# A change to a kernel

A Trainium2 kernel in Tile for eight cores. Each change is traced through the code before it is run; then its result is given, and at the end why.

## The reference

~~~python
import jax, jax.numpy as jnp
from jax import lax
import numpy as np
D_MODEL = 1024
BATCH = 1
SEQ = 1024
DEPTH = 1
N_META = 16
HEAD_DIM = 64
ATTN_HEADS = (D_MODEL // 2) // HEAD_DIM
KV_HEADS = 2
GQA_GROUP = ATTN_HEADS // KV_HEADS
ATTN_WIDTH = ATTN_HEADS * HEAD_DIM
KV_WIDTH = KV_HEADS * HEAD_DIM
LRU_WIDTH = D_MODEL // 2
LRU_BLOCKS = 8
LRU_BLOCK = LRU_WIDTH // LRU_BLOCKS
LRU_C = 8.0
CONV_WIDTH = 4
WINDOW = 128
BLOCK = 128
PAD = BLOCK - N_META
MIX_WIDTH = ATTN_WIDTH + LRU_WIDTH
IN_WIDTH = ATTN_WIDTH + 2 * KV_WIDTH + 2 * LRU_WIDTH
D_FF = 4 * D_MODEL
EPS = 1e-6
NEG = -1e30
kernel_name = "hymba_griffin_swa_sink_hybrid"
def rmsnorm(x, g):
    xf = x.astype(jnp.float32)
    y = xf * lax.rsqrt(jnp.mean(xf * xf, axis=-1, keepdims=True) + EPS)
    return (y * g.astype(jnp.float32)).astype(x.dtype)
def causal_depthwise_conv(x, w, b):
    c = x.shape[-1]
    y = lax.conv_general_dilated(
        x, w[:, None, :].astype(x.dtype), window_strides=(1,),
        padding=[(CONV_WIDTH - 1, 0)],
        dimension_numbers=("NWC", "WIO", "NWC"), feature_group_count=c)
    return y + b.astype(x.dtype)
def rg_lru(x, w_a, b_a, w_x, b_x, lam):
    bsz, t, _ = x.shape
    xb = x.reshape(bsz, t, LRU_BLOCKS, LRU_BLOCK)
    gate_r = jnp.einsum("btnc,ncd->btnd", xb, w_a).reshape(bsz, t, LRU_WIDTH) + b_a
    gate_i = jnp.einsum("btnc,ncd->btnd", xb, w_x).reshape(bsz, t, LRU_WIDTH) + b_x
    r = jax.nn.sigmoid(gate_r.astype(jnp.float32))
    i = jax.nn.sigmoid(gate_i.astype(jnp.float32))
    log_a = -LRU_C * r * jax.nn.softplus(-lam.astype(jnp.float32))
    a = jnp.exp(log_a)
    mult = jnp.sqrt(-jnp.expm1(2.0 * log_a))
    u = mult * (i * x.astype(jnp.float32))
    def combine(left, right):
        a_l, b_l = left
        a_r, b_r = right
        return a_l * a_r, a_r * b_l + b_r
    _, h = lax.associative_scan(combine, (a, u), axis=1)
    return h
def sliding_window_attention_with_sinks(q, k, v, sinks):
    bsz, t, _, _ = q.shape
    pad_cfg = ((0, 0), (PAD, 0), (0, 0), (0, 0))
    qp, kp, vp = jnp.pad(q, pad_cfg), jnp.pad(k, pad_cfg), jnp.pad(v, pad_cfg)
    tp = t + PAD
    nb = tp // BLOCK
    qb = qp.reshape(bsz, nb, BLOCK, KV_HEADS, GQA_GROUP, HEAD_DIM)
    kb = kp.reshape(bsz, nb, BLOCK, KV_HEADS, HEAD_DIM)
    vb = vp.reshape(bsz, nb, BLOCK, KV_HEADS, HEAD_DIM)
    blk_pad = ((0, 0), (1, 0), (0, 0), (0, 0), (0, 0))
    kk = jnp.concatenate([jnp.pad(kb, blk_pad)[:, :-1], kb], axis=2)
    vv = jnp.concatenate([jnp.pad(vb, blk_pad)[:, :-1], vb], axis=2)
    scale = HEAD_DIM ** -0.5
    s = jnp.einsum("bnqkgd,bnskd->bnkgqs", qb, kk,
                   preferred_element_type=jnp.float32) * scale
    blk = jnp.arange(nb)[:, None] * BLOCK
    qpos = blk + jnp.arange(BLOCK)[None, :]
    kpos = blk - BLOCK + jnp.arange(2 * BLOCK)[None, :]
    diff = qpos[:, :, None] - kpos[:, None, :]
    valid = (diff >= 0) & (diff < WINDOW) & (kpos[:, None, :] >= PAD)
    s = jnp.where(valid[None, :, None, None], s, NEG)
    sink = sinks.astype(jnp.float32).reshape(1, 1, KV_HEADS, GQA_GROUP, 1, 1)
    m = jnp.maximum(jnp.max(s, axis=-1, keepdims=True), sink)
    p = jnp.exp(s - m)
    denom = jnp.sum(p, axis=-1, keepdims=True) + jnp.exp(sink - m)
    o = jnp.einsum("bnkgqs,bnskd->bnqkgd", (p / denom).astype(v.dtype), vv)
    return o.reshape(bsz, tp, ATTN_WIDTH)[:, PAD:]
def setup_float32(seed: int = 0) -> dict:
    key = jax.random.key(0)
    ks = jax.random.split(key, 20)
    f32 = jnp.float32
    def nrm(k, shape, scale):
        return jax.random.normal(k, shape, f32) * scale
    u = jax.random.uniform(ks[10], (DEPTH, LRU_WIDTH), f32, 0.9, 0.999)
    a0 = u ** (1.0 / LRU_C)
    lru_lambda = jnp.log(a0) - jnp.log1p(-a0)
    return {
        "x": nrm(ks[0], (BATCH, SEQ, D_MODEL), 1.0),
        "meta_tokens": nrm(ks[1], (N_META, D_MODEL), 1.0),
        "g_pre_mix": 1.0 + nrm(ks[2], (DEPTH, D_MODEL), 0.05),
        "w_in": nrm(ks[3], (DEPTH, D_MODEL, IN_WIDTH), D_MODEL ** -0.5),
        "conv_w": nrm(ks[4], (DEPTH, CONV_WIDTH, LRU_WIDTH), CONV_WIDTH ** -0.5),
        "conv_b": nrm(ks[5], (DEPTH, LRU_WIDTH), 0.01),
        "w_a": nrm(ks[6], (DEPTH, LRU_BLOCKS, LRU_BLOCK, LRU_BLOCK), LRU_BLOCK ** -0.5),
        "b_a": nrm(ks[7], (DEPTH, LRU_WIDTH), 0.01),
        "w_x": nrm(ks[8], (DEPTH, LRU_BLOCKS, LRU_BLOCK, LRU_BLOCK), LRU_BLOCK ** -0.5),
        "b_x": nrm(ks[9], (DEPTH, LRU_WIDTH), 0.01),
        "lru_lambda": lru_lambda,
        "attn_sinks": nrm(ks[11], (DEPTH, ATTN_HEADS), 0.5),
        "w_out": nrm(ks[12], (DEPTH, MIX_WIDTH, D_MODEL), MIX_WIDTH ** -0.5),
        "g_post_mix": 1.0 + nrm(ks[13], (DEPTH, D_MODEL), 0.05),
        "g_pre_ffn": 1.0 + nrm(ks[14], (DEPTH, D_MODEL), 0.05),
        "w_ff1": nrm(ks[15], (DEPTH, D_MODEL, D_FF), D_MODEL ** -0.5),
        "w_ff2": nrm(ks[16], (DEPTH, D_FF, D_MODEL), D_FF ** -0.5),
        "g_post_ffn": 1.0 + nrm(ks[17], (DEPTH, D_MODEL), 0.05),
    }
def reference_float32(x, meta_tokens, g_pre_mix, w_in, conv_w, conv_b, w_a, b_a, w_x, b_x,
              lru_lambda, attn_sinks, w_out, g_post_mix, g_pre_ffn, w_ff1, w_ff2,
              g_post_ffn):
    bsz = x.shape[0]
    meta = jnp.broadcast_to(meta_tokens[None].astype(x.dtype), (bsz, N_META, D_MODEL))
    h = jnp.concatenate([meta, x], axis=1)
    t = h.shape[1]
    split_at = [ATTN_WIDTH, ATTN_WIDTH + KV_WIDTH, ATTN_WIDTH + 2 * KV_WIDTH,
                ATTN_WIDTH + 2 * KV_WIDTH + LRU_WIDTH]
    for l in range(DEPTH):
        u = rmsnorm(h, g_pre_mix[l])
        z = u @ w_in[l]
        q, k, v, xr, yr = jnp.split(z, split_at, axis=-1)
        attn = sliding_window_attention_with_sinks(
            q.reshape(bsz, t, ATTN_HEADS, HEAD_DIM),
            k.reshape(bsz, t, KV_HEADS, HEAD_DIM),
            v.reshape(bsz, t, KV_HEADS, HEAD_DIM),
            attn_sinks[l])
        xr = causal_depthwise_conv(xr, conv_w[l], conv_b[l])
        hr = rg_lru(xr, w_a[l], b_a[l], w_x[l], b_x[l], lru_lambda[l])
        rec = (jax.nn.gelu(yr.astype(jnp.float32)) * hr).astype(h.dtype)
        mix = jnp.concatenate([attn.astype(h.dtype), rec], axis=-1) @ w_out[l]
        h = h + rmsnorm(mix, g_post_mix[l])
        u = rmsnorm(h, g_pre_ffn[l])
        f = jnp.square(jax.nn.relu(u @ w_ff1[l])) @ w_ff2[l]
        h = h + rmsnorm(f, g_post_ffn[l])
    return h[:, N_META:]
_drawn_inputs = setup_float32
def setup_float32(seed=0):
    import zlib
    import numpy as np
    out = dict(_drawn_inputs(seed))
    spreads = {}
    factors = {'b_a': 33.567, 'b_x': 25.66, 'attn_sinks': 8.0}
    for name, (base, spread) in spreads.items():
        noise = np.random.default_rng([zlib.crc32(name.encode()), seed]).standard_normal(out[name].shape)
        drawn = base * np.exp(spread * noise) if base else spread * noise
        out[name] = __import__('jax').numpy.asarray(drawn.astype(out[name].dtype))
    for name, factor in factors.items():
        out[name] = (out[name] * factor).astype(out[name].dtype)
    return out
def setup_inputs():
    return {k: jnp.asarray(v).astype(jnp.bfloat16) for k, v in setup_float32(0).items()}
def reference(**inputs):
    out = reference_float32(**{k: v.astype(jnp.float32) for k, v in inputs.items()})
    return jax.tree.map(lambda v: v.astype(jnp.bfloat16), out)
~~~

## The kernel

This version passes the check below. Parts that the changes do not touch are left out, as marked.

~~~python
import concourse.bass as bass
import concourse.tile as tile
from concourse import mybir
from concourse.libnrt import (
    CoreAddress,
    get_dma_mask_from_physical,
    logical_to_physical_core_id,
)
from concourse.masks import make_identity
BF = mybir.dt.bfloat16
F32 = mybir.dt.float32
ACT = mybir.ActivationFunctionType
OP = mybir.AluOpType
AX = mybir.AxisListType
# ... lines 15 to 19 left out
N_ARMS = 512
# ... lines 21 to 27 stand in the diff
        "conv_w": (None, None, "hbm"),
        "conv_b": (None, "hbm"),
        "w_a": (None, "hbm", None, None),
        "b_a": (None, "hbm"),
# ... lines 32 to 38 left out
def _route(arm, r):
# ... lines 40 to 53 left out
def kernel(tc, ins, outs):
# ... lines 55 to 59 left out
    ):
        _body(tc, nc, ins, outs, const, work, psum)
def _body(tc, nc, ins, outs, const, work, psum):
    out = outs[0][0]
    x_in = ins["x"][0]
# ... lines 65 to 77 stand in the diff
    w_yr = const.tile([128, 8, 256], BF, name="w_yr")
    w_q = const.tile([128, 8, 256], BF, name="w_q")
    w_k = const.tile([128, 8, 128], BF, name="w_k")
# ... lines 81 to 85 left out
    before = const.tile([128, 8], F32, name="before")
# ... lines 87 to 91 left out
    vec = const.tile([20, 128], BF, name="vec")
# ... lines 93 to 111 stand in the diff
    w2 = ins["w_ff2"][0].rearrange("(k p) d -> p k d", p=128)
    nc.vector.memset(xh[0][0:112, :], 0.0)
    with tc.manual_schedule(engines={SP}):
        for arm in tc.SwitchCoreId([SP], n=N_ARMS):
            r = arm.logical % 8
            g, p = r // 2, r % 2
            for w in range(2):
# ... lines 119 to 124 left out
                if w == 0:
                    for dst, src in (
                        (vec[0:8, :], ins["g_pre_mix"][0].rearrange("(k p) -> k p", p=128)),
                        (vec[8:10, :], ins["lru_lambda"][0].rearrange("(t p) -> t p", p=128)),
                        (vec[10:18, :], ins["conv_w"][0].rearrange("w (t p) -> (w t) p", p=128)),
                        (vec[18:20, :], ins["conv_b"][0].rearrange("(t p) -> t p", p=128)),
                        (wa[:], ins["w_a"][0].rearrange("(t i) c d -> (i c) t d", i=2)),
                        (wx[:], ins["w_x"][0].rearrange("(t i) c d -> (i c) t d", i=2)),
# ... lines 133 to 142 stand in the diff
                    out=wo[:, 2 * half : 2 * half + 2, :],
                    in_=w_out[lo : lo + 256, :].rearrange("(k p) d -> p k d", p=128),
                )
        nc.sync.dma_start(out=gom[:], in_=ins["g_post_mix"][0:1, :].to_broadcast([128, 1024]))
# ... lines 147 to 150 left out
        for d in range(2):
            for c in range(0, 16, 2):
                cols = slice(d * 512, d * 512 + 512)
                pieces.append((ff2[c // 4][:, c % 4 : c % 4 + 2, cols], w2[:, c : c + 2, cols]))
        sent = []
        for dst, src in pieces:
            one = nc.sync.dma_start(out=dst, in_=src)
            if len(sent) >= DEPTH:
                tc.add_manual_dep(
                    one.ins, sent[-DEPTH].ins.name,
                    mybir.DependencyInfo(mybir.DependencyClass.Sync, mybir.DependencyReason.DATA),
                    reason="short queue",
# ... lines 163 to 177 stand in the diff
    gpmf, cbf = vf[:, 0:8], vf[:, 18:20]
    gpff = const.tile([128, 8], F32, name="gpff")
    c4 = const.tile([128, 2], F32, name="c4")
    diag = const.tile([128, 2, 4, 128], BF, name="diag")
    sinkf = const.tile([128, 4], F32, name="sinkf")
    nsink = const.tile([128, 4], F32, name="nsink")
    nmask = const.tile([128, 8], F32, name="nmask")
    nmates = const.tile([128, 8], F32, name="nmates")
    def stt(out, in0, scalar, in1, op0, op1):
        nc.vector.scalar_tensor_tensor(out=out, in0=in0, scalar=scalar, in1=in1, op0=op0, op1=op1)
    def ts(out, in0, s1, s2, op0, op1=None):
        kw = {} if op1 is None else dict(op1=op1)
        nc.vector.tensor_scalar(out=out, in0=in0, scalar1=s1, scalar2=s2, op0=op0, **kw)
    def tt(out, in0, in1, op):
        nc.vector.tensor_tensor(out=out, in0=in0, in1=in1, op=op)
    def mm(out, lhs, rhs, first, last):
        nc.tensor.matmul(out, lhs, rhs, start=first, stop=last)
# ... lines 195 to 198 left out
        for _ in range(14):
# ... lines 200 to 211 left out
        for dst, src in ((wab, wa), (wxb, wx)):
# ... lines 213 to 229 left out
        for arm in tc.SwitchCoreId([POOL], n=N_ARMS):
# ... lines 231 to 244 left out
    def ffn_params():
        vt2 = ps("vt2", 0, (128, 8), BF)
        nc.tensor.transpose(vt2[:], vec2[:], ident[0:8, 0:8])
        nc.vector.tensor_copy(gpff[:], vt2[:])
    def sumsq(eng, src, dst):
        n = src.shape[1]
        if eng is nc.scalar:
            nc.scalar.activation(j1[:, 0:n], src, ACT.Square, accum_out=dst)
        else:
            nc.vector.tensor_tensor_reduce(
                out=j2[:, 0:n], in0=src, in1=src, scale=1.0, scalar=0.0,
                op0=OP.mult, op1=OP.add, accum_out=dst,
            )
    def rstd32(a, b, name):
# ... lines 259 to 262 left out
        else:
            ts(e[:], a, b, 1024 * EPS, OP.add, OP.add)
        r = work.tile([128, n], F32, name=f"r_{name}", tag=f"r{n}", bufs=4)
        nc.gpsimd.tensor_tensor(out=r[:], in0=e[:], in1=mhalf[:, 0:n], op=OP.pow)
# ... lines 267 to 273 stand in the diff
        for i, k in enumerate(ks):
            nc.tensor.transpose(p[:, i, :], src[:, k * 128 : k * 128 + 128], ident[:])
        return p
    def scale_dve(dst, p, gain):
        n = p.shape[1]
        tt(dst, p, gain[:, 0:n].unsqueeze(2).to_broadcast([128, n, 128]), OP.mult)
    def scale_act(dst, p, gain):
        for i in range(p.shape[1]):
            nc.scalar.activation(dst[:, i, :], p[:, i, :], ACT.Copy, scale=gain[:, i : i + 1])
# ... lines 283 to 332 stand in the diff
                self.w, self.n = w, f"w{w}"
                n = self.n
                self.uta = work.tile([128, 5, 256], BF, name=f"uta_{n}", tag="uta")
                self.utb = work.tile([128, 3, 256], BF, name=f"utb_{n}", tag="utb")
            def u(self, k, lo, hi):
# ... lines 338 to 362 stand in the diff
                for t in range(2):
                    for k in range(8):
                        mm(zv[:, t, :], w_xr[:, k, t * 128 : t * 128 + 128], self.u(k, 109, 256), k == 0, k == 7)
                self.xr = self.f("xr", [128, 2, 147], BF, 2)
                nc.scalar.copy(self.xr[:], zv)
            def conv(self):
                zc = ps(f"zc_{self.n}", self.w)
                zv = zc[:, 0:288].rearrange("p (t c) -> p t c", t=2)
# ... lines 371 to 376 stand in the diff
            def gates(self):
                th = []
                for what, wb, bias in (("r", wab, ba), ("i", wxb, bx)):
                    zg = ps(f"zg{what}_{self.n}", self.w)
# ... lines 381 to 387 stand in the diff
                self.thr, self.thi = th
            def decay(self):
# ... lines 390 to 397 stand in the diff
                nc.scalar.activation(self.a[:], self.ylog[:], ACT.Exp)
            def decay2(self):
                self.a1 = self.f("a1", [128, 2, 144])
                stt(self.a1[:], self.a[:], 1.0, self.ic[:], OP.add, OP.mult)
                self.cum = self.f("cum", [128, 2, 144])
                for t in range(2):
                    nc.vector.tensor_tensor_scan(
# ... lines 405 to 414 stand in the diff
                self.hl = self.f("hl", [128, 2, 144])
                for t in range(2):
                    nc.vector.tensor_tensor_scan(
                        self.hl[:, t, :], self.a[:, t, :], u[:, t, :], 0.0, op0=OP.mult, op1=OP.add
# ... lines 419 to 422 left out
            def exchange(self):
                w = self.w
                inc = cc.remote_dma_broadcast_einops(
                    ag[w][:], self.ex[:].rearrange("p t e -> p (t e)"), remote_sem=s_ag[w],
                    repeat="R p f -> S p R f",
                )
                cc.wait_inc(s_ag[w], inc, acquire=[ag[w][:]])
            def fold(self, keep, skip, init, name):
# ... lines 431 to 439 left out
                for t in range(2):
                    nc.vector.tensor_tensor_scan(
                        st[:, t, :], am[:, :, t], hm[:, :, t],
                        0.0 if init is None else init[:, t, 7:8], op0=OP.mult, op1=OP.add,
# ... lines 444 to 460 stand in the diff
                self.gy = self.f("gy", [128, 2, 128])
                stt(self.gy[:].rearrange("p t c -> p (t c)"), self.yin[:], 1.0, self.zy_, OP.add, OP.mult)
            def gated(self):
                self.g1 = self.f("g1", [128, 2, 128])
# ... lines 465 to 494 stand in the diff
                for i in range(2):
                    s = ps(f"s{i}_{self.n}", self.w)
                    rows = slice(i * 64, i * 64 + 64)
                    for j in range(2):
                        o = s[:, j * 256 : j * 256 + 256]
# ... lines 500 to 523 stand in the diff
                tt(self.den[:], self.den[:], self.es[:], OP.add)
                rd = self.f("rd", [128, 4], bufs=2)
                nc.vector.reciprocal(out=rd[:], in_=self.den[:])
# ... lines 527 to 555 left out
            def states(self):
                h0 = self.fold(before, nmask, carry[0], f"in_{self.n}")
                self.rec = self.f("rec", [128, 2, 128], BF, 2)
                for t in range(2):
                    stt(self.rec[:, t, :], self.g2[:, t, :], h0[:, t, 7:8], self.g1[:, t, :], OP.mult, OP.add)
            def carry_on(self):
# ... lines 562 to 586 stand in the diff
                rr = rstd32(ssh[:], None, "f" + self.n)
                self.rr = rr
            def hstats2(self):
                self.r2 = const.tile([128, 1], F32, name=f"r2_{self.n}")
                ts(self.r2[:], self.rr[:], self.rr[:], 1024.0, OP.mult, OP.mult)
        class Ffn:
            def __init__(self, m):
                self.m, self.w, self.n = m, m.w, m.n
                self.act = const.tile([128, 16, 128], BF, name=f"act_{self.n}")
                self.fin = const.tile([128, 1024], BF, name=f"fin_{self.n}")
                self.z = [None] * 3
            def up(self, i):
                z = ps(f"zf{i}_{self.n}", 0, (128, 4, 128))
                for j in range(4):
                    for k in range(8):
                        mm(z[:, j, :], ff1[i][:, k, j * 128 : j * 128 + 128], self.m.ht(k), k == 0, k == 7)
                self.zf = z
            def relu2(self, i):
                rl = work.tile([128, 4, 128], F32, name=f"rl{i}_{self.n}", tag="rl")
                nc.scalar.activation(rl[:], self.zf[:], ACT.Relu)
                tt(self.act[:, i * 4 : i * 4 + 4, :], rl[:], rl[:], OP.mult)
            def down(self, i, cs=range(16)):
                lo, hi = ((0, 512), (512, 768), (768, 1024))[i]
                if cs[0] == 0:
                    self.z[i] = acc(f"z2{i}_{self.n}", hi - lo)
# ... lines 612 to 784 stand in the diff
~~~

## The check

Each version is built for the chip and then run in the instruction-level simulator with its race detector on. The run must end, and the outputs must be finite and agree with the reference within bounds. A version can fail by a data race, a semaphore race, a deadlock, NaN or inf, wrong values, a read of memory that it has not written, or a refusal by the build. The simulator fills memory that was never written with NaN and refuses most reads of bytes that still belong to an earlier tile. Tile gives a tile its slot at its first write; tiles of one tag take their slots in the order in which the code first writes them, while other ready work may be reordered; a deadlock over slots is found when the kernel is built. The race detector takes semaphore waits and drains, with what follows from them, as order. Queue order serves between TensorE's matmuls and transposes, except in the row-tile case below; on another engine it does not order a compute instruction's write after an earlier compute instruction's read, whatever the distance. It also counts as data races, when nothing orders them, two engines on one PSUM bank and 32-partition quadrant, reads included; two matmuls from different row tiles of one tiling mode into one bank and quadrant; and two Pool instructions in which different Q7 cores both read or both write the same 16 partitions, the cores being counted from each operand's start partition. A wait on an engine's compute instruction covers its earlier compute instructions. Most reads of SBUF or PSUM bytes last written under another tensor's name are refused, padding included.

## Change 1, to the kernel above

~~~diff
--- before.py
+++ after.py
@@ -21,7 +21,6 @@
 GROUP = [list(range(8))]
 NEG = -1e30
 EPS = 1e-6
-LN_QUARTER = -1.3862943611198906
 DEPTH = 4
 def input_shard_spec():
     return {
@@ -65,13 +64,15 @@
     w_in = ins["w_in"][0].rearrange("(k p) c -> p k c", p=128)
     w_out = ins["w_out"][0]
     def ps(name, w, shape=(128, 512), dtype=F32):
-        return psum.tile(list(shape), dtype, name=name, tag=f"g{w}", bufs=3 - w)
+        return psum.tile(list(shape), dtype, name=name, tag=f"g{w}", bufs=3)
     def acc(name, n=512, dtype=F32):
-        return psum.tile([128, n], dtype, name=name, tag="acc", bufs=3)
+        return psum.tile([128, n], dtype, name=name, tag="acc", bufs=2)
     ag = [const.tile([128, 8, 4], F32, name=f"ag{w}") for w in range(2)]
     mrx = [[const.tile([128, 512], BF, name=f"mrx{w}{d}") for d in range(2)] for w in range(2)]
-    frx = [[const.tile([128, 512], BF, name=f"frx{w}{d}") for d in range(2)] for w in range(2)]
-    orx = [const.tile([128, 3, 1024], BF, name=f"orx{w}") for w in range(2)]
+    frx = [
+        [const.tile([128, n], BF, name=f"frx{w}{d}") for d, n in enumerate((512, 256, 256))] for w in range(2)
+    ]
+    orx = [[const.tile([128, 3, 512], BF, name=f"orx{w}{d}") for d in range(2)] for w in range(2)]
     xo = [const.tile([128, 1024], BF, name=f"xo{w}") for w in range(2)]
     xh = [const.tile([128, 1024], BF, name=f"xh{w}") for w in range(2)]
     w_xr = const.tile([128, 8, 256], BF, name="w_xr")
@@ -93,19 +94,21 @@
     vec2 = const.tile([8, 128], BF, name="vec2")
     wa = const.tile([128, 2, 64], BF, name="wa")
     wx = const.tile([128, 2, 64], BF, name="wx")
-    ba = const.tile([1, 256], BF, name="ba")
-    bx = const.tile([1, 256], BF, name="bx")
+    ba = const.tile([128, 256], BF, name="ba")
+    bx = const.tile([128, 256], BF, name="bx")
     sink = const.tile([128, 4], BF, name="sink")
     wab = const.tile([128, 2, 128], BF, name="wab")
     wxb = const.tile([128, 2, 128], BF, name="wxb")
     gom = const.tile([128, 1024], BF, name="gom")
     gof = const.tile([128, 1024], BF, name="gof")
+    nc.vector.memset(ba[:], 0.0)
+    nc.vector.memset(bx[:], 0.0)
     nc.vector.memset(wab[:], 0.0)
     nc.vector.memset(wxb[:], 0.0)
     ld2 = nc.gpsimd.dma_start
     nc.scalar.activation(warm[:], warm[:], ACT.Softplus)
-    ld2(out=ba[:], in_=ins["b_a"][:, :])
-    ld2(out=bx[:], in_=ins["b_x"][:, :])
+    ld2(out=ba[0:1, :], in_=ins["b_a"][:, :])
+    ld2(out=bx[0:1, :], in_=ins["b_x"][:, :])
     ld2(out=sink[:], in_=ins["attn_sinks"][0:1, :].to_broadcast([128, 4]))
     ld2(out=vec2[:], in_=ins["g_pre_ffn"][0].rearrange("(k p) -> k p", p=128))
     w1 = ins["w_ff1"][0].rearrange("(k p) f -> p k f", p=128)
@@ -133,10 +136,10 @@
                     ):
                         nc.sync.dma_start(out=dst, in_=src)
                     nc.sync.dma_start(out=w_xr[:], in_=w_in[:, :, 768 + p * 256 : 1024 + p * 256])
-                    nc.sync.dma_start(out=w_k[:, :, 0:64], in_=w_in[:, :, 512 + p * 64 : 576 + p * 64])
                     nc.sync.dma_start(out=w_v[:], in_=w_in[:, :, 640 + p * 64 : 704 + p * 64])
                     nc.sync.dma_start(out=w_q[:], in_=w_in[:, :, p * 256 : 256 + p * 256])
-                    nc.sync.dma_start(out=w_yr[:], in_=w_in[:, :, 1280 + p * 256 : 1536 + p * 256])
+                    nc.sync.dma_start(out=w_k[:, :, 0:64], in_=w_in[:, :, 512 + p * 64 : 576 + p * 64])
+            nc.sync.dma_start(out=w_yr[:], in_=w_in[:, :, 1280 + p * 256 : 1536 + p * 256])
             for half in range(2):
                 lo = half * 512 + p * 256
                 nc.sync.dma_start(
@@ -163,15 +166,12 @@
                 )
             sent.append(one)
         nc.sync.dma_start(out=gof[:], in_=ins["g_post_ffn"][0:1, :].to_broadcast([128, 1024]))
-    ones = const.tile([1, 144], BF, name="ones")
+    ones = const.tile([128, 144], BF, name="ones")
     nc.vector.memset(ones[:], 1.0)
     mhalf = const.tile([128, 2], F32, name="mhalf")
     nc.vector.memset(mhalf[:], -0.5)
     zero = const.tile([128, 144], F32, name="zero")
     nc.vector.memset(zero[:], 0.0)
-    tiny = const.tile([128, 2], F32, name="tiny")
-    nc.vector.memset(tiny[:, 0:1], 1e-37)
-    nc.vector.memset(tiny[:, 1:2], LN_QUARTER)
     j1 = const.tile([128, 1024], BF, name="j1")
     j2 = const.tile([128, 1024], BF, name="j2")
     vf = const.tile([128, 20], F32, name="vf")
@@ -267,7 +267,7 @@
         return r
     def turn(src, w, name, ks):
         n = len(ks)
-        if w == 0 and n < 5:
+        if w == 0 and n < 4:
             p = acc(f"p_{name}", n * 128, BF)[:].rearrange("p (k c) -> p k c", k=n)
         else:
             p = ps(f"p_{name}", w, (128, n, 128), BF)[:]
@@ -283,50 +283,57 @@
     LO, HI = list(range(5)), list(range(5, 8))
     with tc.collective(
         replica_groups=GROUP,
-        shared_outs=[t[:] for t in (*ag, *mrx[0], *mrx[1], *frx[0], *frx[1], *orx)],
-        sems=12,
+        shared_outs=[t[:] for t in (*ag, *mrx[0], *mrx[1], *frx[0], *frx[1], *orx[0], *orx[1])],
+        sems=16,
     ) as cc, tc.manual_schedule(engines={PE, ACTE, DVE, POOL}):
-        s_ag, s_mix, s_f, s_out = (
-            cc.sems[0:2], (cc.sems[2:4], cc.sems[4:6]), (cc.sems[6:8], cc.sems[8:10]), cc.sems[10:12]
-        )
+        s_ag = cc.sems[0:2]
+        s_mix = (cc.sems[2:4], cc.sems[4:6])
+        s_f = (cc.sems[6:9], cc.sems[9:12])
+        s_out = (cc.sems[12:14], cc.sems[14:16])
         class PairNorm:
-            def __init__(self, rx, sems, gain, res, dst, name):
-                self.rx, self.sems, self.gain, self.res, self.dst, self.name = rx, sems, gain, res, dst, name
-                self.ss = work.tile([128, 2], F32, name=f"ssp_{name}", tag="ssp")
-                self.mp, self.mix, self.mg = [None] * 2, [None] * 2, [None] * 2
-            def evict(self, d, zs, scale=None):
-                mp = work.tile([128, 512], BF, name=f"mp{d}_{self.name}", tag=f"mp{d}", bufs=1)
-                for i, z in enumerate(zs):
-                    o = mp[:, i * 256 : i * 256 + z.shape[1]]
-                    if i == 0:
-                        nc.scalar.activation(o, z[:], ACT.Copy, scale=1.0 if scale is None else scale[:])
-                    elif scale is None:
-                        nc.vector.tensor_copy(o, z[:])
-                    else:
-                        ts(o, z[:], scale[:], None, OP.mult)
-                self.mp[d] = mp
-            def swap(self, d):
+            def __init__(self, widths, rx, sems, gain32, res, dst, name):
+                self.cols, lo = [], 0
+                for n in widths:
+                    self.cols.append(slice(lo, lo + n))
+                    lo += n
+                self.rx, self.sems, self.gain, self.res, self.dst, self.name = rx, sems, gain32, res, dst, name
+                k = len(widths)
+                self.ss = work.tile([128, k], F32, name=f"ssp_{name}", tag=f"ssp{k}")
+                self.mp, self.mix, self.mg = [None] * k, [None] * k, [None] * k
+            def tile(self, what, d):
+                n = self.cols[d].stop - self.cols[d].start
+                return work.tile([128, n], BF, name=f"{what}{d}_{self.name}", tag=f"{what}{d}_{n}", bufs=1)
+            def evict(self, d, z, eng, scale=None):
+                mp = self.mp[d] = self.tile("mp", d)
+                if eng is nc.scalar:
+                    nc.scalar.activation(mp[:], z[:], ACT.Copy, scale=1.0 if scale is None else scale[:])
+                elif scale is None:
+                    nc.vector.tensor_copy(mp[:], z[:])
+                else:
+                    ts(mp[:], z[:], scale[:], None, OP.mult)
+            def send(self, d):
                 for arm in tc.SwitchCoreId([POOL], n=N_ARMS):
                     cc.remote_dma(
                         self.rx[d][:], self.mp[d][:], remote_sem=self.sems[d],
                         **_route(arm, arm.logical % 8 ^ 1),
                     )
+            def wait(self, d):
                 cc.wait_inc(self.sems[d], 16, acquire=[self.rx[d][:]], expected_ns=1200)
             def add(self, d):
-                self.mix[d] = work.tile([128, 512], BF, name=f"mix{d}_{self.name}", tag=f"mix{d}", bufs=1)
+                self.mix[d] = self.tile("mix", d)
                 tt(self.mix[d][:], self.mp[d][:], self.rx[d][:], OP.add)
                 sumsq(nc.scalar, self.mix[d][:], self.ss[:, d : d + 1])
             def weigh(self, d):
-                self.mg[d] = work.tile([128, 512], BF, name=f"mg{d}_{self.name}", tag=f"mg{d}", bufs=1)
-                tt(self.mg[d][:], self.mix[d][:], self.gain[:, d * 512 : d * 512 + 512], OP.mult)
+                self.mg[d] = self.tile("mg", d)
+                tt(self.mg[d][:], self.mix[d][:], self.gain[:, self.cols[d]], OP.mult)
+            def part(self):
+                tt(self.ss[:, 1:2], self.ss[:, 0:1], self.ss[:, 1:2], OP.add)
             def rstd(self):
-                self.r = rstd32(self.ss[:, 0:1], self.ss[:, 1:2], self.name)
-            def scale32(self):
-                self.r32 = work.tile([128, 1], F32, name=f"r32_{self.name}", tag="r32")
-                ts(self.r32[:], self.r[:], 32.0, None, OP.mult)
+                k = len(self.cols)
+                self.r = rstd32(self.ss[:, k - 2 : k - 1], self.ss[:, k - 1 : k], self.name)
             def finish(self, d):
-                c = slice(d * 512, d * 512 + 512)
-                stt(self.dst[:, c], self.mg[d][:], self.r32[:], self.res[:, c], OP.mult, OP.add)
+                c = self.cols[d]
+                stt(self.dst[:, c], self.mg[d][:], self.r[:], self.res[:, c], OP.mult, OP.add)
         carry = [None]
         class Mixer:
             def __init__(self, w):
@@ -338,25 +345,34 @@
                 return self.uta[:, k, lo:hi] if k < 5 else self.utb[:, k - 5, lo:hi]
             def f(self, tag, shape, dtype=F32, bufs=1):
                 return work.tile(list(shape), dtype, name=f"{tag}_{self.n}", tag=tag, bufs=bufs)
-            def stats_dve(self):
-                self.ssx = self.f("ssx", [128, 2], bufs=2)
-                sumsq(nc.vector, xh[self.w][:], self.ssx[:, 1:2])
-            def stats_act(self):
-                sumsq(nc.scalar, xo[self.w][:], self.ssx[:, 0:1])
-            def rstd(self):
-                self.rx = rstd32(self.ssx[:], None, "x" + self.n)
-            def normed(self):
-                self.xs = []
-                for i, src in enumerate((xo[self.w], xh[self.w])):
-                    xs = self.f(f"xs{i}", [128, 1024], BF)
-                    ts(xs[:], src[:], self.rx[:, i : i + 1], 32.0, OP.mult, OP.mult)
-                    self.xs.append(xs)
-            def flip(self, i):
+            def own_stats(self):
+                self.ss = [self.f(f"ss{i}", [128, 2], bufs=2) for i in range(2)]
+                sumsq(nc.scalar, xo[self.w][:], self.ss[0][:, 0:1])
+                self.r = [None, None]
+            def own_rstd(self):
+                self.r[0] = rstd32(self.ss[0][:, 0:1], None, "o" + self.n)
+            def halo_stats(self):
+                sumsq(nc.scalar, xh[self.w][:, 0:512], self.ss[1][:, 0:1])
+                sumsq(nc.vector, xh[self.w][:, 512:1024], self.ss[1][:, 1:2])
+            def halo_rstd(self):
+                self.r[1] = rstd32(self.ss[1][:, 0:1], self.ss[1][:, 1:2], "h" + self.n)
+            def normed(self, i, eng):
+                xs = self.f(f"xs{i}", [128, 1024], BF)
+                eng.tensor_scalar(
+                    out=xs[:], in0=(xo, xh)[i][self.w][:], scalar1=self.r[i][:], scalar2=32.0,
+                    op0=OP.mult, op1=OP.mult,
+                )
+                setattr(self, f"xs{i}", xs)
+            def turn(self, i):
+                xs = getattr(self, f"xs{i}")
+                setattr(self, f"pa{i}", turn(xs, self.w, f"a{i}{self.n}", LO))
+                setattr(self, f"pb{i}", turn(xs, self.w, f"b{i}{self.n}", HI))
+            def turned_dve(self, i):
                 c = slice(128 - 128 * i, 256 - 128 * i)
-                pa = turn(self.xs[i], self.w, f"a{i}{self.n}", LO)
-                pb = turn(self.xs[i], self.w, f"b{i}{self.n}", HI)
-                scale_dve(self.uta[:, :, c], pa, gpmf)
-                scale_act(self.utb[:, :, c], pb, gpmf[:, 5:8])
+                scale_dve(self.uta[:, :, c], getattr(self, f"pa{i}"), gpmf)
+            def turned_act(self, i):
+                c = slice(128 - 128 * i, 256 - 128 * i)
+                scale_act(self.utb[:, :, c], getattr(self, f"pb{i}"), gpmf[:, 5:8])
             def zx(self):
                 self.zx_ = ps(f"zx_{self.n}", self.w)
                 zv = self.zx_[:, 0:294].rearrange("p (t c) -> p t c", t=2)
@@ -371,6 +387,9 @@
                 for t in range(2):
                     for j in range(4):
                         mm(zv[:, t, :], diag[:, t, j, :], self.xr[:, t, j : j + 144], j == 0, j == 3)
+                self.zc_ = zv
+            def conv2(self):
+                zv = self.zc_
                 self.xc = self.f("xc", [128, 2, 144], BF, 2)
                 for t in range(2):
                     ts(self.xc[:, t, :], zv[:, t, :], cbf[:, t : t + 1], None, OP.add)
@@ -381,7 +400,7 @@
                     zv = zg[:, 0:288].rearrange("p (t c) -> p t c", t=2)
                     for t in range(2):
                         mm(zv[:, t, :], wb[:, t, :], self.xc[:, t, :], True, False)
-                        mm(zv[:, t, :], bias[0:1, t * 128 : t * 128 + 128], ones[:], False, True)
+                        mm(zv[:, t, :], bias[:, t * 128 : t * 128 + 128], ones[:], False, True)
                     x = self.f(f"th{what}", [128, 2, 144])
                     nc.scalar.activation(x[:], zv, ACT.Tanh, scale=0.5)
                     th.append(x)
@@ -390,8 +409,10 @@
                 self.ylog = self.f("ylog", [128, 2, 144])
                 for t in range(2):
                     ts(self.ylog[:, t, :], self.thr[:, t, :], 1.0, c4[:, t : t + 1], OP.add, OP.mult)
+            def decay_ic(self):
                 self.ic = self.f("ic", [128, 2, 144])
                 stt(self.ic[:], self.thi[:], 1.0, self.xc[:], OP.add, OP.mult)
+            def decay_act(self):
                 self.tn = self.f("tn", [128, 2, 144])
                 nc.scalar.activation(self.tn[:], self.ylog[:], ACT.Tanh, scale=0.5)
                 self.a = self.f("a", [128, 2, 144])
@@ -405,10 +426,8 @@
                         self.cum[:, t, :], self.a[:, t, :], zero[:], 1.0, op0=OP.mult, op1=OP.add
                     )
             def root(self):
-                ln = self.f("ln", [128, 2, 144])
-                nc.scalar.activation(ln[:], self.tn[:], ACT.Ln, bias=tiny[:, 0:1], scale=-1.0)
                 self.rt = self.f("root", [128, 2, 144])
-                nc.scalar.activation(self.rt[:], ln[:], ACT.Exp, bias=tiny[:, 1:2], scale=0.5)
+                nc.scalar.activation(self.rt[:], self.tn[:], ACT.Sqrt, scale=-0.0625)
             def scan(self):
                 u = self.f("u", [128, 2, 144])
                 tt(u[:], self.rt[:], self.a1[:], OP.mult)
@@ -444,17 +463,21 @@
                     )
                 return st
             def zy(self):
-                self.zy_ = acc(f"zy_{self.n}")[:, 0:256]
+                self.zy_ = ps(f"zy_{self.n}", self.w)[:, 0:256]
                 for t in range(2):
                     for k in range(8):
                         mm(
                             self.zy_[:, t * 128 : t * 128 + 128], w_yr[:, k, t * 128 : t * 128 + 128],
                             self.u(k, 128, 256), k == 0, k == 7,
                         )
-                ysq = self.f("ysq", [128, 256])
-                nc.scalar.activation(ysq[:], self.zy_, ACT.Square, scale=(0.044715 * 0.7978845608028654) ** 0.5)
+            def ysq(self):
+                self.ysq_ = self.f("ysq", [128, 256])
+                nc.scalar.activation(
+                    self.ysq_[:], self.zy_, ACT.Square, scale=(0.044715 * 0.7978845608028654) ** 0.5
+                )
+            def yin_(self):
                 self.yin = self.f("yin", [128, 256])
-                stt(self.yin[:], ysq[:], 0.7978845608028654, self.zy_, OP.add, OP.mult)
+                stt(self.yin[:], self.ysq_[:], 0.7978845608028654, self.zy_, OP.add, OP.mult)
             def gate(self):
                 nc.scalar.activation(self.yin[:], self.yin[:], ACT.Tanh)
             def gate2(self):
@@ -465,30 +488,34 @@
                 nc.gpsimd.tensor_tensor(out=self.g1[:], in0=self.hl[:, :, 16:144], in1=self.gy[:], op=OP.mult)
                 self.g2 = self.f("g2", [128, 2, 128])
                 nc.gpsimd.tensor_tensor(out=self.g2[:], in0=self.cum[:, :, 16:144], in1=self.gy[:], op=OP.mult)
-            def zkv(self):
-                z = acc(f"zkv_{self.n}")
-                for k in range(8):
-                    mm(z[:, 0:256], w_k[:, k, :], self.u(k, 0, 256), k == 0, k == 7)
+            def zv(self):
+                z = self.zkv_ = acc(f"zkv_{self.n}")
                 for b in range(2):
                     for k in range(8):
                         mm(
                             z[:, 256 + b * 64 : 320 + b * 64], self.u(k, b * 128, b * 128 + 128), w_v[:, k, :],
                             k == 0, k == 7,
                         )
+            def zk(self):
+                for k in range(8):
+                    mm(self.zkv_[:, 0:256], w_k[:, k, :], self.u(k, 0, 256), k == 0, k == 7)
+            def kt_(self):
                 self.kt = self.f("kt", [128, 256], BF, 2)
-                nc.scalar.copy(self.kt[:], z[:, 0:256])
+                nc.vector.tensor_copy(self.kt[:], self.zkv_[:, 0:256])
+            def v_(self):
                 self.v = self.f("v", [128, 2, 64], BF, 2)
-                nc.scalar.copy(self.v[:], z[:, 256:384].rearrange("p (b d) -> p b d", b=2))
-            def zq(self):
-                z = acc(f"zq_{self.n}")
-                for t in range(2):
-                    for k in range(8):
-                        mm(
-                            z[:, t * 128 : t * 128 + 128], w_q[:, k, t * 128 : t * 128 + 128],
-                            self.u(k, 128, 256), k == 0, k == 7,
-                        )
+                nc.scalar.copy(self.v[:], self.zkv_[:, 256:384].rearrange("p (b d) -> p b d", b=2))
+            def zq(self, t):
+                if t == 0:
+                    self.zq_ = acc(f"zq_{self.n}")
+                for k in range(8):
+                    mm(
+                        self.zq_[:, t * 128 : t * 128 + 128], w_q[:, k, t * 128 : t * 128 + 128],
+                        self.u(k, 128, 256), k == 0, k == 7,
+                    )
+            def qt_(self):
                 self.qt = self.f("qt", [128, 2, 128], BF, 2)
-                nc.scalar.copy(self.qt[:], z[:, 0:256].rearrange("p (t c) -> p t c", t=2))
+                nc.scalar.copy(self.qt[:], self.zq_[:, 0:256].rearrange("p (t c) -> p t c", t=2))
             def scores(self):
                 self.rm = self.f("rm", [128, 4], bufs=2)
                 self.sc = []
@@ -500,24 +527,25 @@
                         mm(o, self.qt[rows, j, :], self.kt[rows, :], True, False)
                         mm(o, ident[:], mask[self.w][:], False, True)
                     self.sc.append(s)
-            def maxima(self):
-                for i in range(2):
-                    nc.vector.tensor_reduce(
-                        out=self.rm[:, 2 * i : 2 * i + 2], in_=self.sc[i][:].rearrange("p (j c) -> p j c", j=2),
-                        axis=AX.X, op=OP.max,
-                    )
-                self.nm = self.f("nm", [128, 4], bufs=2)
-                stt(self.nm[:], self.rm[:], -0.125, nsink[:], OP.mult, OP.min)
-                self.sm = self.f("sm", [128, 4], bufs=2)
-                tt(self.sm[:], sinkf[:], self.nm[:], OP.add)
-            def exps(self):
-                self.den = self.f("den", [128, 4], bufs=2)
-                self.pr = self.f("pr", [128, 4, 256], BF)
-                for h in range(4):
+            def maxima(self, i):
+                if i == 0:
+                    self.nm = self.f("nm", [128, 4], bufs=2)
+                    self.sm = self.f("sm", [128, 4], bufs=2)
+                    self.den = self.f("den", [128, 4], bufs=2)
+                    self.pr = self.f("pr", [128, 4, 256], BF)
+                c = slice(2 * i, 2 * i + 2)
+                nc.vector.tensor_reduce(
+                    out=self.rm[:, c], in_=self.sc[i][:].rearrange("p (j c) -> p j c", j=2), axis=AX.X, op=OP.max
+                )
+                stt(self.nm[:, c], self.rm[:, c], -0.125, nsink[:, c], OP.mult, OP.min)
+            def exps(self, i):
+                for h in range(2 * i, 2 * i + 2):
                     nc.scalar.activation(
-                        self.pr[:, h, :], self.sc[h // 2][:, h % 2 * 256 : h % 2 * 256 + 256], ACT.Exp,
+                        self.pr[:, h, :], self.sc[i][:, h % 2 * 256 : h % 2 * 256 + 256], ACT.Exp,
                         bias=self.nm[:, h : h + 1], scale=0.125, accum_out=self.den[:, h : h + 1],
                     )
+            def sink_(self):
+                tt(self.sm[:], sinkf[:], self.nm[:], OP.add)
                 self.es = self.f("es", [128, 4], bufs=2)
                 nc.scalar.activation(self.es[:], self.sm[:], ACT.Exp)
             def probs(self):
@@ -562,25 +590,24 @@
                 carry[0] = self.fold(mates, nmates, None, "all")
             def project(self, part):
                 if part == 0:
-                    self.zm = [acc(f"zm{i}_{self.n}", n) for i, n in enumerate((512, 256, 256))]
+                    self.zm = [acc(f"zm{i}_{self.n}") for i in range(2)]
                 src = self.rec if part else self.cat
-                for z, lo, hi in zip(self.zm, (0, 512, 768), (512, 768, 1024)):
+                for z, lo, hi in zip(self.zm, (0, 512), (512, 1024)):
                     for c in range(2):
                         mm(z[:], src[:, c, :], wo[:, 2 * part + c, lo:hi], part == 0 and c == 0, part == 1 and c == 1)
             def norm(self):
                 w = self.w
                 self.h = const.tile([128, 1024], BF, name=f"h_{self.n}")
-                self.pn = PairNorm(mrx[w], s_mix[w], gom, xo[w], self.h, "m" + self.n)
-                self.hta = const.tile([128, 5, 128], BF, name=f"hta_{self.n}")
-                self.htb = const.tile([128, 3, 128], BF, name=f"htb_{self.n}")
+                self.pn = PairNorm((512, 512), mrx[w], s_mix[w], gom, xo[w], self.h, "m" + self.n)
+                self.hta = const.tile([128, 4, 128], BF, name=f"hta_{self.n}")
+                self.htb = const.tile([128, 4, 128], BF, name=f"htb_{self.n}")
             def hflip(self):
                 pa = turn(self.h, self.w, f"ha{self.n}", [0, 1, 2, 3])
                 pb = turn(self.h, self.w, f"hb{self.n}", [4, 5, 6, 7])
-                scale_dve(self.hta[:, 0:4, :], pa, gpff)
-                scale_dve(self.hta[:, 4:5, :], pb[:, 0:1, :], gpff[:, 4:5])
-                scale_act(self.htb[:], pb[:, 1:4, :], gpff[:, 5:8])
+                scale_act(self.hta[:], pa, gpff)
+                scale_dve(self.htb[:], pb, gpff[:, 4:8])
             def ht(self, k):
-                return self.hta[:, k, :] if k < 5 else self.htb[:, k - 5, :]
+                return self.hta[:, k, :] if k < 4 else self.htb[:, k - 4, :]
             def hstats(self):
                 ssh = self.f("ssh", [128, 1], bufs=2)
                 sumsq(nc.scalar, self.h[:], ssh[:])
@@ -612,173 +639,232 @@
                 for c in cs:
                     mm(self.z[i][:], self.act[:, c, :], ff2[c // 4][:, c % 4, lo:hi], c == 0, c == 15)
             def norm(self):
-                self.pn = PairNorm(frx[self.w], s_f[self.w], gof, self.m.h, self.fin, "e" + self.n)
-            def deliver(self):
-                w, fin = self.w, self.fin
+                self.pn = PairNorm((512, 256, 256), frx[self.w], s_f[self.w], gof, self.m.h, self.fin, "e" + self.n)
+            def deliver(self, d):
+                w, fin, rx, sem = self.w, self.fin, orx[self.w][d], s_out[self.w][d]
+                c = slice(d * 512, d * 512 + 512)
                 for arm in tc.SwitchCoreId([POOL, SP], n=N_ARMS):
                     r_ = arm.logical % 8
                     g, p = r_ // 2, r_ % 2
                     if r_ == 0:
-                        nc.sync.dma_start(out=out[w * 512 : w * 512 + 128, :], in_=fin[:])
+                        nc.sync.dma_start(out=out[w * 512 : w * 512 + 128, c], in_=fin[:, c])
                         total = sum(_n_engines(arm, s, 0) for s in range(2, 8))
-                        cc.wait_inc(s_out[w], total, acquire=[orx[w][:]])
+                        cc.wait_inc(sem, total, acquire=[rx[:]])
                         nc.sync.dma_start(
-                            out=out[w * 512 + 128 : w * 512 + 512, :].rearrange("(g p) d -> p g d", p=128),
-                            in_=orx[w][:],
+                            out=out[w * 512 + 128 : w * 512 + 512, c].rearrange("(g p) d -> p g d", p=128),
+                            in_=rx[:],
                         )
                     elif g:
                         rows = slice(p * 64, p * 64 + 64)
-                        cc.remote_dma(
-                            orx[w][rows, g - 1, :], fin[rows, :], remote_sem=s_out[w], **_route(arm, 0)
-                        )
+                        cc.remote_dma(rx[rows, g - 1, :], fin[rows, c], remote_sem=sem, **_route(arm, 0))
         A, B = Mixer(0), Mixer(1)
-        A.stats_dve()
-        A.stats_act()
-        A.rstd()
+        def gain32(g):
+            nc.gpsimd.tensor_scalar(out=g[:], in0=g[:], scalar1=32.0, scalar2=None, op0=OP.mult)
+        A.own_stats()
+        A.own_rstd()
+        A.halo_stats()
+        A.halo_rstd()
+        A.normed(0, nc.vector)
         vec_params()
+        A.normed(1, nc.vector)
         conv_params(0, nc.gpsimd)
-        build_masks()
-        A.normed()
-        A.flip(0)
-        A.flip(1)
+        A.turn(0)
+        A.turn(1)
+        for i in range(2):
+            A.turned_dve(i)
+            A.turned_act(i)
         conv_params(1, nc.vector)
         gate_params()
+        build_masks()
         A.zx()
-        A.zkv()
+        A.zv()
         A.conv()
-        A.zq()
+        B.own_stats()
+        A.conv2()
+        B.halo_stats()
+        A.zq(0)
         A.gates()
+        A.zk()
+        A.zq(1)
+        B.own_rstd()
+        B.halo_rstd()
+        B.normed(0, nc.gpsimd)
+        B.normed(1, nc.gpsimd)
+        A.decay()
+        A.decay_ic()
+        A.decay_act()
+        A.kt_()
+        A.qt_()
+        A.v_()
+        A.root()
         late_params()
         A.zy()
         A.scores()
-        A.decay()
-        A.gate()
         A.decay2()
-        A.gate2()
-        A.maxima()
-        A.root()
+        A.maxima(0)
+        A.ysq()
+        B.turn(0)
+        B.turn(1)
         A.scan()
         A.exchange()
+        A.yin_()
+        A.gate()
+        A.maxima(1)
+        A.gate2()
         A.gated()
-        B.stats_dve()
-        A.exps()
-        B.stats_act()
+        gain32(gom)
+        A.exps(0)
+        A.exps(1)
+        A.sink_()
+        B.turned_dve(0)
+        B.turned_dve(1)
+        B.turned_act(0)
         A.probs()
         A.turned()
-        B.rstd()
-        B.normed()
+        B.turned_act(1)
         A.attend()
-        ffn_params()
         A.project(0)
         A.states()
         A.project(1)
         A.norm()
-        A.pn.evict(0, A.zm[0:1])
-        A.pn.evict(1, A.zm[1:3])
-        A.pn.swap(0)
-        A.pn.swap(1)
-        B.flip(0)
-        B.flip(1)
+        A.pn.evict(0, A.zm[0], nc.scalar)
+        A.pn.evict(1, A.zm[1], nc.vector)
+        A.pn.send(0)
+        A.pn.send(1)
+        A.pn.wait(0)
+        A.pn.wait(1)
+        ffn_params()
         B.zx()
+        B.zv()
+        B.conv()
         A.pn.add(0)
+        A.pn.add(1)
+        B.conv2()
+        B.zq(0)
         A.pn.weigh(0)
-        A.pn.add(1)
         A.pn.rstd()
         A.pn.weigh(1)
-        B.zkv()
-        B.conv()
-        A.pn.scale32()
+        B.gates()
+        B.zk()
+        B.zq(1)
         A.pn.finish(0)
         A.pn.finish(1)
         A.hflip()
-        A.carry_on()
-        B.zq()
+        B.kt_()
+        B.decay()
+        B.decay_ic()
+        B.qt_()
+        B.v_()
+        B.zy()
         FA = Ffn(A)
         FA.up(0)
-        B.gates()
-        FA.relu2(0)
-        A.hstats()
-        A.hstats2()
-        B.zy()
+        B.decay_act()
+        B.root()
+        B.decay2()
         B.scores()
-        B.decay()
-        B.gate()
+        B.ysq()
         FA.up(1)
-        B.decay2()
-        B.gate2()
-        B.maxima()
-        B.root()
         B.scan()
         B.exchange()
+        B.yin_()
+        FA.relu2(0)
+        B.gate()
+        B.maxima(0)
+        B.maxima(1)
+        B.gate2()
         B.gated()
+        A.carry_on()
+        B.exps(0)
+        B.exps(1)
+        B.sink_()
         FA.relu2(1)
-        B.exps()
         B.probs()
         FA.up(2)
-        FA.relu2(2)
         B.turned()
         FA.up(3)
         B.attend()
+        FA.relu2(2)
+        A.hstats()
+        A.hstats2()
+        gain32(gof)
         FA.relu2(3)
         B.project(0)
         B.states()
         B.project(1)
         B.norm()
-        B.pn.evict(0, B.zm[0:1])
-        B.pn.evict(1, B.zm[1:3])
-        B.pn.swap(0)
-        B.pn.swap(1)
+        B.pn.evict(0, B.zm[0], nc.scalar)
+        B.pn.evict(1, B.zm[1], nc.vector)
+        B.pn.send(0)
+        B.pn.send(1)
+        B.pn.wait(0)
+        B.pn.wait(1)
         FA.down(0)
         B.pn.add(0)
         B.pn.weigh(0)
         B.pn.add(1)
         B.pn.rstd()
         B.pn.weigh(1)
-        B.pn.scale32()
         B.pn.finish(0)
         B.pn.finish(1)
         FA.norm()
-        FA.pn.evict(0, FA.z[0:1], A.r2)
-        FA.pn.swap(0)
+        FA.pn.evict(0, FA.z[0], nc.scalar, A.r2)
+        FA.pn.send(0)
+        FA.pn.wait(0)
         B.hflip()
         FA.down(1)
-        FA.down(2)
         B.hstats()
         B.hstats2()
-        FA.pn.evict(1, FA.z[1:3], A.r2)
-        FA.pn.swap(1)
+        FA.pn.add(0)
+        FA.pn.weigh(0)
+        FA.pn.evict(1, FA.z[1], nc.scalar, A.r2)
+        FA.pn.send(1)
+        FA.pn.wait(1)
+        FA.down(2)
+        FA.pn.evict(2, FA.z[2], nc.scalar, A.r2)
+        FA.pn.send(2)
+        FA.pn.wait(2)
         FB = Ffn(B)
         FB.up(0)
-        FA.pn.add(0)
-        FA.pn.weigh(0)
+        FA.pn.add(1)
+        FA.pn.part()
+        FA.pn.weigh(1)
         FB.relu2(0)
         FB.up(1)
-        FA.pn.add(1)
+        FA.pn.add(2)
         FA.pn.rstd()
-        FA.pn.weigh(1)
-        FA.pn.scale32()
-        FA.pn.finish(0)
-        FA.pn.finish(1)
-        FA.deliver()
+        FA.pn.weigh(2)
         FB.relu2(1)
+        for d in range(3):
+            FA.pn.finish(d)
+        FA.deliver(0)
+        FA.deliver(1)
         FB.up(2)
         FB.relu2(2)
         FB.up(3)
         FB.relu2(3)
         FB.down(0)
         FB.norm()
-        FB.pn.evict(0, FB.z[0:1], B.r2)
-        FB.pn.swap(0)
+        FB.pn.evict(0, FB.z[0], nc.scalar, B.r2)
+        FB.pn.send(0)
+        FB.pn.wait(0)
         FB.pn.add(0)
         FB.pn.weigh(0)
         FB.down(1)
+        FB.pn.evict(1, FB.z[1], nc.scalar, B.r2)
+        FB.pn.send(1)
+        FB.pn.wait(1)
+        FB.pn.add(1)
+        FB.pn.part()
+        FB.pn.weigh(1)
         FB.down(2)
-        FB.pn.evict(1, FB.z[1:3], B.r2)
-        FB.pn.swap(1)
-        FB.pn.add(1)
+        FB.pn.evict(2, FB.z[2], nc.scalar, B.r2)
+        FB.pn.send(2)
+        FB.pn.wait(2)
+        FB.pn.add(2)
         FB.pn.rstd()
-        FB.pn.weigh(1)
-        FB.pn.scale32()
+        FB.pn.weigh(2)
         FB.pn.finish(0)
+        FB.deliver(0)
         FB.pn.finish(1)
-        FB.deliver()
+        FB.pn.finish(2)
+        FB.deliver(1)
~~~

### Trace

1. Hunks in order.
   - `LN_QUARTER` goes.
   - PSUM tags: `g0` and `g1` get 3 slots each, `acc` gets 2; `frx` and `orx` are split.
   - `ba`, `bx` and `ones` grow to 128 rows.
   - The `w_k` and `w_yr` loads move; `tiny` goes.
   - `turn` sends only n < 4 to `acc`; sems go from 12 to 16.
   - `PairNorm` takes widths, with separate send and wait.
   - Mixer methods are split; `root` uses Sqrt; `zy` moves to `g{w}`; `zm` becomes two tiles; `hta`/`htb` become 4+4.
   - `deliver(d)` sends halves; the call order at the end is rewritten.

2. PSUM slots. Before: 3 + 2 + 3 = 8 banks. After: 3 + 3 + 2 = 8 banks. The Trainium skill gives 8 banks of 2 KiB per partition. A [128,512] F32 tile is 2048 bytes, one bank, and the two `zm` tiles are that size. The count fits.

3. Does `acc` with two slots jam? Printed first writes run: A's `pb0`, `pb1`, `zkv`, `zq`, `zm0`, `zm1`, then B's `zkv`, `zq`, `zm0`, `zm1`, then FA's z0, z1, z2, then FB's z0, z1, z2. `zkv` takes the slot of `pb0`, read by `A.turned_act(0)` earlier in the code. `zm0` and `zm1` need `zkv`, released by `kt_` and `v_`, and `zq`, released by `qt_`, all earlier. FA's z2 needs z0, evicted by `FA.pn.evict(0, ...)` before `FA.down(2)`. What `turned` and `attend` take is left out.

4. Does `g1` jam at `B.turn(0)`, `B.turn(1)`? With w = 1 each call takes two tiles, so four tiles meet three slots. `pb1` waits for `pa0`, which is read by `B.turned_dve(0)`, later in the code on VectorE. The VectorE work before that read is `scan`, `yin_`, `maxima(1)`, `gate2` and the first line of `sink_`. Its PE inputs are `zy` and `scores`, both issued before `B.turn`. TensorE stalls while VectorE runs on, so the printed lines hold no cycle. The stall delays `A.turned`, which also comes after `B.turned_dve`.

5. `g1` afterwards, up to `B.scores`: `pa0`, `pb0`, `pa1`, `pb1`, `zx`, `zc`, `zgr`, `zgi`, `zy`, `s0`, `s1`. `s0` takes the slot of `zgr`, read by the Tanh in `gates`; `s1` takes that of `zgi`. Both reads come earlier in the code.

6. Bias matmul: `bias[:, t * 128 ...]` against 128 rows of `ones`. Rows 1 to 127 of `ba` are written by `nc.vector.memset(ba[:], 0.0)` and row 0 by the load, so the sum is the bias alone. Nothing unwritten is read.

7. `root`: was exp(0.5·ln(1e-37 − tn) + ln(1/4)), which is sqrt(−tn)/4. Now it is Sqrt(−0.0625·tn), the same number. Is the argument negative? `a` is exp of `ylog` and must be a decay, so `ylog` ≤ 0 and tn ≤ 0; the lines that fill `c4` are left out. On that reading there is no NaN.

8. `zv` before `zk` in one bank: `zk` starts a group with start=True after the `zv` groups at columns 256 to 383 have closed. The Trainium skill says that such a matmul clears written-bits over the bank, not data, so the V columns stay.

9. Gain: `gain32(gom)` multiplies by 32 in place on Pool, from SBUF, exactly in bf16, before `A.pn.weigh`; `finish` then uses `r` alone. `gain32(gof)` precedes `FA.pn.weigh(0)`. `B.normed(.., nc.gpsimd)` also has only SBUF operands. Legal.

10. Sems: `s_mix` 2–5 after `s_ag` 0–1, `s_f` 6–11, `s_out` 12–15: 16 in all, one per chunk and window. Each `send` is followed by its own `wait` for 16. `part` folds ss0 into ss1, and `rstd` then adds columns 1 and 2, giving the sum of all three. The moved `w_yr` load sits after the w loop, once per arm.

11. Now the FFN calls in the new order. `up` ends with `self.zf = z`, and `relu2(i)` reads `self.zf[:]`. There is one attribute, not indexed by i. Does every `relu2(i)` still follow `up(i)` with no other `up` between? The old sequence was `FA.up(0)`, `FA.relu2(0)`, `FA.up(1)`, `FA.relu2(1)`, `FA.up(2)`, `FA.relu2(2)`, `FA.up(3)`, `FA.relu2(3)`: yes.

12. The new sequence for FA, other calls dropped: `FA.up(0)`, `FA.up(1)`, `FA.relu2(0)`, `FA.relu2(1)`, `FA.up(2)`, `FA.up(3)`, `FA.relu2(2)`, `FA.relu2(3)`. By hand:
   - After `up(0)`, `zf` is `zf0`; after `up(1)`, `zf` is `zf1`.
   - `relu2(0)` reads `zf1` into `act[:, 0:4, :]`.
   - `relu2(1)` reads `zf1` again into `act[:, 4:8, :]`.
   - After `up(3)`, `zf` is `zf3`; `relu2(2)` puts it into `act[:, 8:12, :]` and `relu2(3)` puts it into `act[:, 12:16, :]`.

   `zf0` and `zf2` are never read. No line between rebinds the name: `hstats` and `gain32` touch other tensors.

13. Could `zf1` be released between its two reads? Its accessors include both activations, so it lives through `relu2(1)`. It was written in full over 4 × 128 columns by the matmuls of `up(1)`. No race, stale read or NaN follows. `zf0`, never read, needs only its writers to end, so its slot frees.

14. The effect: `down` multiplies `act[:, c, :]` by `ff2[c // 4][:, c % 4, lo:hi]`. For c = 0 it pairs hidden rows of block 1 with the `w_ff2` rows of block 0; for c = 5 the pair is right; for c = 8 it pairs block 3 with block 2's weights. Half of the 16 terms use unrelated activations. The sum is then normalised to unit rms and added to h, so window A's rows are off by an amount of order one. The partner exchange adds the other core's equally wrong half.

15. FB for comparison: `FB.up(0)`, `FB.relu2(0)`, `FB.up(1)`, `FB.relu2(1)`, and so on, each read before the next `up`. Window B's FFN is right; A's faults do not reach `carry_on`, which uses the recurrence states.

16. `deliver(0)` and `deliver(1)` come after all three `FA.pn.finish(d)`. For FB, `deliver(0)` follows `finish(0)`, which covers columns 0 to 511, exactly the sent slice. Closed.

17. Weighing: the four-tile `g1` queue is the only deadlock candidate and has no printed cycle. The misdirected `self.zf` is fixed in Python while the kernel is traced, so it holds on every schedule. The forecast is a run that ends cleanly with finite but wrong rows for window A.

Verdict before the run: it gives wrong values (chance of passing: 3 in 100).

### Result

The version gave wrong values.

~~~text
AssertionError: relative error 3.717636e-01 > 2e-2
assert 0.37176360396003527 < 0.02
~~~

## Trying a fix

Steps 11 and 12 found it: window A's `relu2(0)` and `relu2(2)` read the wrong `self.zf`. Step 14's wrong terms give the finite relative error 3.717636e-01 against 2e-2. The repair must keep one handle per block, which preserves the change's interleaved call order.

~~~diff
--- before.py
+++ after.py
@@ -623,4 +623,5 @@
                 self.fin = const.tile([128, 1024], BF, name=f"fin_{self.n}")
                 self.z = [None] * 3
+                self.zf = [None] * 4
             def up(self, i):
                 z = ps(f"zf{i}_{self.n}", 0, (128, 4, 128))
@@ -628,8 +629,8 @@
                     for k in range(8):
                         mm(z[:, j, :], ff1[i][:, k, j * 128 : j * 128 + 128], self.m.ht(k), k == 0, k == 7)
-                self.zf = z
+                self.zf[i] = z
             def relu2(self, i):
                 rl = work.tile([128, 4, 128], F32, name=f"rl{i}_{self.n}", tag="rl")
-                nc.scalar.activation(rl[:], self.zf[:], ACT.Relu)
+                nc.scalar.activation(rl[:], self.zf[i][:], ACT.Relu)
                 tt(self.act[:, i * 4 : i * 4 + 4, :], rl[:], rl[:], OP.mult)
             def down(self, i, cs=range(16)):
~~~

Each `relu2(i)` now reads the tile of its own `up(i)`, so `down` pairs matching blocks. The new risk is that `zf0` and `zf1` live together, as do `zf2` and `zf3`. Tag `g0` has three slots, and `relu2(0)` comes before `FA.up(2)` and `FA.up(3)`, so no slot waits on a later read. PSUM stays at 8 banks. A numerical fault in another part could still have been hidden, but none shows in the printed lines. Chance of passing: 92 in 100.

The patched version passed the check.

The run confirms that one handle per block cures the fault; its two hunks make only that change, so nothing else is credited with the pass, and the patched version was not run on a chip. The program now reads all four `up` results. The patch adds no order beyond those reads and gives up no part of the change: `FA.up(1)` still comes before `FA.relu2(0)`. The printed lines show no other place to mend.

## Why change 1 failed

A method call binds a tile while the kernel is traced, so a handle kept in one attribute means the tile that was stored last. The rule comes from the code. Before the change these lines were safe because each `relu2(i)` preceded the next `up`. A chip would compute the same wrong sums, since the wrong tile is in the program itself.

The trace in hindsight. Steps 11 and 12 decided it by listing the `up` and `relu2` calls in old and new order, and they hold; step 14 carried it to half of the 16 terms. Step 3 rested partly on the left-out `turned` and `attend`, step 7 on the left-out `c4`, and step 15 on the left-out lines of `fold`, which the one line of `carry_on` calls. The patched version keeps the four `g1` tiles of `B.turn`, the two `acc` slots, the Sqrt and the 16 semaphores, so the check finds no deadlock, NaN or race there.

To carry over. When calls are reordered so that a second producer runs before the first one's consumer, check whether the tile handle between them sits in one attribute that the second call rebinds; free slots and sound dependencies do not protect it.
